# A change to a kernel

A Trainium2 kernel in raw Bass. Each change is traced through the code before it is run; then its result is given, and at the end why.

## The inputs

From the reference program:

~~~python
D_MODEL = 1024
BATCH = 1
SEQ = 256
DEPTH = 2
D_FF = 2816
NORM_EPS = 1e-6
N_BRANCH = 3
RW_HEADS = 8
RW_HEAD_DIM = 64
RW_WIDTH = RW_HEADS * RW_HEAD_DIM
RW_DECAY_RANK = 64
RW_ICL_RANK = 64
RW_VRES_RANK = 32
RW_GATE_RANK = 128
RW_GN_EPS = 64e-5
CV_CHANNELS = 512
CONV_TAPS = 31
CV_LN_EPS = 1e-5
MLA_HEADS = 8
MLA_Q_RANK = 384
MLA_KV_RANK = 256
MLA_NOPE = 64
MLA_ROPE = 32
MLA_QK = MLA_NOPE + MLA_ROPE
MLA_V = 64
ROPE_THETA = 10000.0
Q_BLOCK = 128
RW_COLS = 3 * RW_WIDTH + 2 * RW_DECAY_RANK + 2 * RW_ICL_RANK + RW_GATE_RANK
CV_COLS = 2 * CV_CHANNELS
MLA_COLS = MLA_Q_RANK + MLA_KV_RANK + MLA_ROPE
GATE_COLS = N_BRANCH * D_MODEL
N_IN = RW_COLS + CV_COLS + MLA_COLS + GATE_COLS
kernel_name = 'hybrid_rwkv7_conformer_mla_encoder'
~~~

The reference program's inputs, by name, type and shape:

~~~text
x: float32 [1, 256, 1024]
positions: int32 [1, 256]
norm_ffn1: float32 [2, 1024]
ffn1_w1: float32 [2, 1024, 2816]
ffn1_w3: float32 [2, 1024, 2816]
ffn1_w2: float32 [2, 2816, 1024]
norm_mix: float32 [2, 1024]
w_in: float32 [2, 1024, 6688]
rw_mu: float32 [2, 1920]
rw_w0: float32 [2, 2, 512]
rw_w_up: float32 [2, 2, 64, 512]
rw_a0: float32 [2, 2, 512]
rw_a_up: float32 [2, 2, 64, 512]
rw_g_up: float32 [2, 128, 512]
rw_k_k: float32 [2, 512]
rw_k_a: float32 [2, 512]
rw_r_k: float32 [2, 8, 64]
rw_v0: float32 [1, 512]
rw_v_down: float32 [1, 1024, 32]
rw_v_up: float32 [1, 32, 512]
rw_gn_g: float32 [2, 512]
rw_gn_b: float32 [2, 512]
rw_w_branch: float32 [2, 512, 1024]
cv_dw_w: float32 [2, 31, 512]
cv_dw_b: float32 [2, 512]
cv_ln_g: float32 [2, 512]
cv_ln_b: float32 [2, 512]
cv_w_branch: float32 [2, 512, 1024]
mla_q_norm: float32 [2, 384]
mla_w_uq: float32 [2, 384, 768]
mla_kv_norm: float32 [2, 256]
mla_w_ukv: float32 [2, 256, 1024]
mla_qk_q_g: float32 [2, 96]
mla_qk_k_g: float32 [2, 96]
mla_w_branch: float32 [2, 512, 1024]
w_o: float32 [2, 1024, 1024]
norm_ffn2: float32 [2, 1024]
ffn2_w1: float32 [2, 1024, 2816]
ffn2_w3: float32 [2, 1024, 2816]
ffn2_w2: float32 [2, 2816, 1024]
~~~

## The kernel

This version passes the check below. Parts that the changes do not touch are left out, as marked.

~~~python
import numpy as np
from contextlib import ExitStack
import concourse.bass as bass
import concourse.mybir as mybir
F = mybir.dt.float32
R = mybir.dt.float32r
BF = mybir.dt.bfloat16
ALU = mybir.AluOpType
ACT = mybir.ActivationFunctionType
AX = mybir.AxisListType
P = 128
D = 1024
S = 256
DEPTH = 2
FF = 2816
KC = D // P
NFF = FF // P
NT = S // P
# ... lines 19 to 23 left out
RC = RW // P
# ... lines 25 to 45 left out
RAW, HL = 3, 3
# ... lines 47 to 53 left out
BRANCH_ORDER = (2, 1, 0)
# ... lines 55 to 125 left out
    sc = np.ones((P, 2, S))
    sc[:, 0, ::C] = 0
    sc[:, 1, C - 1::C] = 0
    put("scan", sc)
    freq = 10000.0 ** (-np.arange(0, ROPE, 2) / ROPE)
    f = np.zeros((P, 1))
    f[:, 0] = np.tile(freq, 2 * P // ROPE)
    put("freq", f)
    put("eps", np.tile(np.array([NORM_EPS, GN_EPS, LN_EPS, 0.0]), (P, 1)))
    return c, masks
PIECES = KC
PAIRS = RC
FILL_A = {"latent squares": 12, "latents normed": 24, "squares": 20, "inverse": 10, "turned": 12, "scored": 20}
for _p in range(PAIRS):
    FILL_A.update({("pair", _p): 8, ("turned pair", _p): 6, ("mixed pair", _p): 9 + _p % 2})
FILL_R = {"key sums": 6, "decay": 8, "nu": 5, "values": 13}
for _d in range(2):
    FILL_R.update({("kr", _d): (14, 4)[_d], ("tk", _d): (4, 6)[_d], ("pairs", _d, 0): (5, 12)[_d],
                   ("pairs", _d, 1): (6, 14)[_d], ("x", _d): (4, 20)[_d], ("o", _d): (3, 16)[_d]})
    FILL_R.update({("state", _d, i): n for i, n in enumerate(((2, 4, 4), (10, 8, 6))[_d])})
# ... lines 146 to 151 stand in the diff
        self.pieces, self.done = 0, 0
    def at(self, point, lag=0):
        assert self.points.pop(0) == point, point
        self.pieces += self.plan[point]
        while self.done < self.pieces // self.unit - lag:
            next(self.work)
            self.done += 1
    def finish(self):
        assert not self.points
        while self.done < self.pieces // self.unit:
            next(self.work)
            self.done += 1
class Steps:
    def __init__(self, sem, name, known):
        self.sem, self.name, self.known = sem, name, known
        self.now, self.n, self.layer = {}, 0, 0
    def mark(self, key):
        self.n += 1
        assert key not in self.now, key
        self.now[key] = self.n
        return self.sem, 1
    def at(self, key):
        if self.known is None:
            return self.sem, 1
        total, values = self.known[self.name]
        return self.sem, self.layer * total + values[key]
    def counted(self):
        return self.n, self.now
def program(nc, x, pos, stream, vecs, cst_in, msk_in, lora, wuq_in, wukv_in, out, known):
    ctx = ExitStack()
    with ctx:
# ... lines 183 to 199 left out
        gs = sb("gs", [P, 2, S])
# ... lines 201 to 213 left out
        banks = ctx.enter_context(nc.psum_tensor("banks", [P, 8, 512], F))
        bank = [banks[:, i, :] for i in range(8)]
# ... lines 216 to 230 left out
        merged = view(4 * Q1, KC, S)
# ... lines 232 to 289 left out
        def cc(name, n, at=0, rows=P):
# ... lines 291 to 308 left out
        tile_used = sem("tile_used")
# ... lines 310 to 319 left out
        vec = Steps(sem("vector_step"), "vec", known)
        act = Steps(sem("scalar_step"), "act", known)
        ten = Steps(sem("tensor_step"), "ten", known)
        poo = Steps(sem("pool_step"), "poo", known)
# ... lines 324 to 327 left out
        def layers(eng):
            loop = eng.Fori(0, DEPTH)
            L = loop.__enter__()
            for steps in (vec, act, ten, poo):
# ... lines 332 to 349 left out
                sp.wait_ge(vec.sem, 1 if known is None else (DEPTH - 1) * known["vec"][0] +
                           known["vec"][1][("residual", 1, m)])
# ... lines 352 to 354 left out
        def _(pool):
# ... lines 356 to 358 left out
            def first_norm(base):
                for c in range(1, KC - 1):
# ... lines 361 to 364 left out
                    nc.gpsimd.tensor_tensor(fsq[:, 0, :], fsq[:, 0, :], fsq[:, c, :], ALU.add).then_inc(first_sums, 1)
            def norm(i):
                for c in range(1, KC - 1):
                    pool.wait_ge(*act.at(("squares", i, c)))
                    if c > 1:
                        pool.wait_ge(*poo.at(("sums", i, c - 1)))
                    settled(pool)
                    nc.gpsimd.tensor_tensor(fsq[:, 0, :], fsq[:, 0, :], fsq[:, c, :], ALU.add)\
                        .then_inc(*poo.mark(("sums", i, c)))
# ... lines 374 to 376 left out
            pool.wait_ge(*vec.at(("g lo", 0, 2)))
# ... lines 378 to 385 left out
            for c in range(KC):
                nc.gpsimd.tensor_tensor(fsq[:, c, :], xT[:, c, :], rstd[:, 1, :], ALU.mult)\
                    .then_inc(*poo.mark(("x normed", c)))
            pool.wait_ge(*vec.at(("h lo", KC - 1)))
            settled(pool)
            nc.gpsimd.memset(upad[:, :, 0:HALF], 0.0).then_inc(*poo.mark("pad left"))
            nc.gpsimd.memset(upad[:, :, HALF + S:], 0.0).then_inc(*poo.mark("pad right"))
            pool.wait_ge(*act.at("cv mean"))
            settled(pool)
            for c in range(RC):
                nc.gpsimd.tensor_tensor(cvo[:, c, :], cvo[:, c, :], cv_st[:, 0, :], ALU.subtract)\
                    .then_inc(*poo.mark(("cv centred", c)))
            pool.wait_ge(*vec.at("cv inverse"))
            pool.wait_ge(*act.at("cv squares"))
            pool.wait_ge(*poo.at(("cv centred", RC - 1)))
            settled(pool)
            for c in range(RC):
                nc.gpsimd.tensor_tensor(cvo[:, c, :], cvo[:, c, :], cv_st[:, 1, :], ALU.mult)\
                    .then_inc(*poo.mark(("cv normed", c)))
            for c in range(RC):
                pool.wait_ge(*act.at(("cv weighted", c)))
                settled(pool)
                nc.gpsimd.tensor_tensor(cvo[:, c, :], cvo[:, c, :], cv_sq[:, c, :], ALU.mult)\
                    .then_inc(*poo.mark(("cv act", c)))
            for c in range(RC):
                pool.wait_ge(*act.at(("u hi", 1, c)))
                pool.wait_ge(*poo.at(("cv act", c)))
                settled(pool)
                nc.gpsimd.tensor_tensor(c_lo[:, c, :], cvo[:, c, :], c_hi[:, c, :].bitcast(F), ALU.subtract)\
                    .then_inc(*poo.mark(("u", 1, c)))
            norm(2)
            pool.wait_ge(*vec.at(("hx lo", 2, KC - 1)))
# ... lines 418 to 426 left out
        def _(pe):
            TE = nc.tensor
            def products(o, wh, wl, hi, lo, first, last, **kw):
                TE.matmul(o, wh, hi, start=first, stop=False, **kw)
                TE.matmul(o, wh, lo, start=False, stop=False, **kw)
                return TE.matmul(o, wl, hi, start=False, stop=last, **kw)
            def col_tile(n, slot, o, hi, lo):
                pe.wait_ge(lo_ready, n + 1 + RAW)
                for k in range(KC):
                    last = products(o, whi[:, slot, k * P:(k + 1) * P], wlo[:, slot, k * P:(k + 1) * P],
                                    hi[:, k, :], lo[:, k, :], k == 0, k == KC - 1)
                last.then_inc(tile_used, 1)
            def first_tiles(part, hi, lo, tiles):
                for n, _, _, _ in tiles:
                    pe.wait_ge(lo_ready, n + 1 + RAW)
                for k in range(KC):
                    pe.wait_ge(*part(k))
                    for n, slot, o, clear in tiles:
                        last = products(o, whi[:, slot, k * P:(k + 1) * P], wlo[:, slot, k * P:(k + 1) * P],
                                        hi[:, k, :], lo[:, k, :], k == 0 and clear, k == KC - 1,
# ... lines 447 to 454 left out
            def norm(i):
# ... lines 456 to 459 left out
                else:
                    pe.wait_ge(*act.at(("squares", i, KC - 1)))
                    pe.wait_ge(*poo.at(("sums", i, KC - 2)))
# ... lines 463 to 465 left out
            def ffn(f, tile0):
                t0 = L * TILES + tile0
                first_tiles((lambda k: (first_lo, L * KC + (k + 1))) if f == 0 else (lambda k: vec.at(("hx lo", 2, k))),
# ... lines 469 to 478 left out
                for b in range(KC * NFF):
# ... lines 480 to 483 left out
                    if m == 0:
                        pe.wait_ge(*vec.at(("g lo", f, j)))
# ... lines 486 to 496 left out
            first_tiles(lambda k: vec.at(("hx lo", 1, k)), hx_hi, hx_lo,
# ... lines 498 to 502 left out
            def tile_pieces(n, o):
                pe.wait_ge(lo_ready, L * TILES + n + 1 + RAW)
                for k in range(KC):
                    if n == T_CV:
                        pe.wait_ge(*vec.at(("h lo", k)))
                    last = products(o, whi[:, n % HL, k * P:(k + 1) * P], wlo[:, n % HL, k * P:(k + 1) * P],
                                    h_hi[:, k, :], h_lo[:, k, :], k == 0, k == KC - 1)
                    if k == KC - 1:
                        last.then_inc(tile_used, 1)
                    yield
            def fill_a():
                for n in range(T_CV, T_BR):
                    if n < T_RW:
                        c, e = (n - T_CV) // 2, (n - T_CV) % 2
                        if c >= 2 and e == 0:
                            pe.wait_ge(*vec.at(("glu", c - 2)))
                        yield from tile_pieces(n, bank[6 + c % 2][:, e * S:(e + 1) * S])
                    else:
                        i = n - T_RW
                        if i < 2:
                            pe.wait_ge(*vec.at(("glu", RC - 2 + i)))
                        else:
                            pe.wait_ge(*act.at(("column", n - 2)))
# ... lines 526 to 534 stand in the diff
                        if late:
                            pe.wait_ge(*vec.at(("merge", BRANCH_ORDER[back // KC], back % KC)))
                            yield from tile_pieces(gates + e, bank[bank0 + (c + e) % nb][:, S:2 * S])
                    pe.wait_ge(lo_ready, L * TILES + y + 1 + RAW)
                    for e in range(2):
# ... lines 540 to 548 stand in the diff
                            if e == 1 and k == RC - 1:
                                last.then_inc(tile_used, 1)
                            yield
                    if not late:
                        for e in range(2):
                            yield from tile_pieces(gates + e, bank[bank0 + (c + e) % nb][:, S:2 * S])
            def fill_r():
                pe.wait_ge(*act.at(("column", T_VD - 1)))
# ... lines 557 to 563 stand in the diff
            fa.at("latent squares")
            pe.wait_ge(*act.at("latent squares"))
            for a, b, o in ((0, QC, 0), (QC, QC + KVC, S)):
                for c in range(a, b):
                    m = TE.matmul(bank[0][:, o:o + S], cc("ones", P), sq_lat[:, c, :], start=c == a, stop=c == b - 1)
            m.then_inc(*ten.mark("latent norms"))
            fa.at("latents normed")
            pe.wait_ge(*vec.at("latents normed"))
            pe.wait_ge(uk_in, L * 32 + 32)
            for j in range(PAIRS):
                for c in range(KVC):
                    m = TE.matmul(bank[2 + j // 2][:, (j % 2) * S:(j % 2 + 1) * S], wukv[:, c, j * P:(j + 1) * P],
                                  lat[:, QC + c, :], start=c == 0, stop=c == KVC - 1)
                if j % 2:
                    m.then_inc(*ten.mark(("k", j // 2)))
            for j in range(2):
                for c in range(QC):
                    m = TE.matmul(bank[0][:, j * S:(j + 1) * S], wuq[:, c, RW + j * P:RW + (j + 1) * P], lat[:, c, :],
                                  start=c == 0, stop=c == QC - 1)
# ... lines 583 to 592 left out
            m.then_inc(*ten.mark("k turned"))
# ... lines 594 to 598 left out
            fa.at("squares")
# ... lines 600 to 611 left out
            fa.at("inverse")
# ... lines 613 to 634 left out
            m.then_inc(*ten.mark("q turned"))
# ... lines 636 to 640 left out
            fa.at("turned")
# ... lines 642 to 676 left out
            fa.at("scored")
            for p in range(PAIRS):
                if p + 1 < PAIRS:
                    scores(p + 1)
                fa.at(("pair", p))
                turn(p)
                fa.at(("turned pair", p))
                mix(p)
                fa.at(("mixed pair", p))
# ... lines 686 to 710 left out
            for d in range(2):
# ... lines 712 to 765 left out
                for q in QUADS:
# ... lines 767 to 769 left out
                    order = [(*m, t, e) for t in range(NT) for i in range(2) for m in members(q)[i::2]
                             for e in range(2)]
                    for x, h, r, j, t, e in order:
# ... lines 773 to 775 left out
                    for x, h, r, j, t, e in order:
# ... lines 777 to 780 left out
                    for x, h, r, j, t, e in order:
# ... lines 782 to 786 left out
                    m.then_inc(*ten.mark(("turned pairs", d, q)))
# ... lines 788 to 867 left out
                if d == 0:
                    pe.wait_ge(*act.at(("sw", 1)))
                    lora(1, 1, (2, 5))
                    pe.wait_ge(*vec.at(("conv", *CONV_TAPS[-1][::-1])))
# ... lines 872 to 929 left out
            pe.wait_ge(*vec.at(("merge", 0, KC - 3)))
            first_tiles(lambda k: vec.at(("m lo", k)), m_hi, m_lo,
                        [(L * TILES + T_WO + e, (T_WO + e) % HL, bank[4 + e][:, 0:S], True) for e in range(2)])
            for c in range(2, KC):
                pe.wait_ge(*vec.at(("x mixed", c - 4) if c >= 4 else ("merge", 0, KC - 4 + c)))
# ... lines 935 to 943 left out
        def _(sc):
            SE = nc.scalar
            def hi(L, m):
                sc.wait_ge(raw_in[m % RAW], (L * (TILES // RAW) + (m // RAW + 1)) * 16)
                sc.wait_ge(tile_used, L * TILES + (m + 1))
                SE.copy(whi[:, m % HL, :], raw[:, m % RAW, :]).then_inc(hi_ready, 1)
# ... lines 950 to 953 left out
            for m in range(HL):
                hi(0, m)
            for c in range(KC):
                SE.activation(fsq[:, c, :], xT[:, c, :], ACT.Square).then_inc(first_squares, 1)
            SE.preload_act_table(ACT.Sigmoid)
            loop, L = layers(sc)
            def used(n):
                sc.wait_ge(tile_used, L * TILES + n + 1 + HL)
            def chunk(i, c):
# ... lines 963 to 968 left out
                sc.wait_ge(*vec.at(("residual", 0, c) if i == 1 else ("x mixed", c)))
                SE.mul(hx_hi[:, c, :], xT[:, c, :], vv("norm_mix" if i == 1 else "norm_ffn2", c))\
                    .then_inc(*act.mark(("hx hi", i, c)))
                SE.activation(fsq[:, c, :], xT[:, c, :], ACT.Square).then_inc(*act.mark(("squares", i, c)))
            def root(i):
# ... lines 974 to 977 left out
                SE.preload_act_table(ACT.Sigmoid)
            def ffn(f, tile0):
                def sig(j):
                    sc.wait_ge(*vec.at(("ab", f, j)))
                    SE.activation(g_s[:, j % 2, :], ab[:, j % 3, 0, :], ACT.Sigmoid).then_inc(*act.mark(("sig", f, j)))
                def g_round(j):
                    sc.wait_ge(*vec.at(("glu", f, j)))
                    SE.copy(gg[:, j, 0, :], g_f[:, j % 2, :]).then_inc(*act.mark(("g hi", f, j)))
                for j in range(NFF):
                    hi(L, tile0 + 2 * j + HL)
                    if j > 1:
                        sig(j - 1)
                    hi(L, tile0 + 2 * j + 1 + HL)
# ... lines 991 to 997 left out
                for n in range(NFF):
                    hi(L, tile0 + 2 * NFF + n + HL)
                    if n in DOWN_ENDS:
                        chunk(1 if f == 0 else 0, DOWN_ENDS.index(n))
                    if f == 0 and n == ROPE_AT + 11:
# ... lines 1003 to 1006 left out
                        SE.preload_act_table(ACT.Sigmoid)
            def h_round(c):
                sc.wait_ge(*poo.at(("x normed", c)))
                SE.mul(h_hi[:, c, :], fsq[:, c, :], vv("norm_mix", c)).then_inc(*act.mark(("h hi", c)))
            ffn(0, T_FFN1)
            hi(L, T_MLA + HL)
            root(1)
            hi(L, T_MLA + 1 + HL)
            hi(L, T_MLA + 2 + HL)
            for a, b in ((0, 2), (2, 5), (5, KC)):
                for c in range(a, b):
                    h_round(c)
                hi(L, T_MLA + (3 if a == 0 else 4 if a == 2 else 5) + HL)
            def fill_a():
                for n in range(T_CV, T_BR):
                    src = bank[6 + (n - T_RW) % 2]
                    used(n)
                    if n < T_RW:
                        if (n - T_CV) % 2:
                            c = (n - T_CV) // 2
                            if c >= 2:
                                sc.wait_ge(*vec.at(("glu", c - 2)))
                            SE.activation(gs[:, c % 2, :], bank[6 + c % 2][:, S:2 * S], ACT.Sigmoid)\
                                .then_inc(*act.mark(("column", n)))
                    elif n < T_VD:
                        i = n - T_RW
                        sc.wait_ge(*(vec.at(("mixed", i - 4) if i >= 4 else "pp edges")))
                        SE.copy(pp[:, i % 4, 1:S + 1], src[:, 0:S])
                        SE.mul(pt[:, i % 4, :], src[:, 0:S], mus[:, 0, i:i + 1]).then_inc(*act.mark(("column", n)))
                    else:
                        sc.wait_ge(*vec.at(("mixed", N_RW - 1)))
                        SE.copy(wag[0:32, 3, :], src[0:32, 0:S]).then_inc(*act.mark(("column", n)))
                    hi(L, n + HL)
                    yield
            def branch_tiles(order, b, bank0, nb):
# ... lines 1042 to 1047 stand in the diff
                    yield
                    for e in range(2):
                        back = KC * order + c + e - 2
                        if back >= 0:
                            sc.wait_ge(*vec.at(("merge", BRANCH_ORDER[back // KC], back % KC)))
                        else:
                            sc.wait_ge(*vec.at(("glu", RC + back)))
                        used(n + 2 if order == 2 else n + 1 + e)
                        SE.activation(gs[:, e, :], bank[bank0 + (c + e) % nb][:, S:2 * S], ACT.Sigmoid)\
                            .then_inc(*act.mark(("gate", b, c + e)))
                        if order < 2 or e == 1:
                            hi(L, n + 1 + e + HL)
                        if order == 2 and c + e >= 2:
                            m_round(c + e - 2)
                        yield
            def m_round(c):
                sc.wait_ge(*vec.at(("merge", 0, c)))
                SE.copy(m_hi[:, c, :], merged[:, c, :]).then_inc(*act.mark(("m hi", c)))
            def fill_r():
                yield from branch_tiles(0, 2, 6, 2)
                yield from branch_tiles(1, 1, 6, 2)
            fa = Filling(FILL_A, fill_a(), PIECES)
# ... lines 1070 to 1074 left out
            fa.at("latent squares")
# ... lines 1076 to 1079 left out
            fa.at("latents normed")
# ... lines 1081 to 1098 left out
            SE.preload_act_table(ACT.Sqrt)
            fa.at("squares")
            sc.wait_ge(*ten.at("sums"))
            SE.activation(rn8[0:2 * SUMS, 0, :], bank[0][0:2 * SUMS, 0:S], ACT.Sqrt, bias=cc("eps", 1, 0, 2 * SUMS),
                          scale=1.0 / QK).then_inc(*act.mark("rms"))
            SE.preload_act_table(ACT.Exp)
            fa.at("inverse")
            fa.at("turned")
            def exps(p):
                sc.wait_ge(*ten.at(("scores", p)))
                sc.wait_ge(*vec.at(("max", p)))
                if p >= 2:
                    sc.wait_ge(*ten.at(("probT", p - 2, 1)))
                for i in range(2 * NT):
                    e, t = i // NT, i % NT
                    SE.activation(prob[p % 2][:, e, t, :], bank[e][:, t * S:(t + 1) * S], ACT.Exp,
                                  bias=mx[:, p % 2, i:i + 1], scale=SCALE, accum_out=mx[:, p % 2, 4 + i:5 + i])\
                        .then_inc(*act.mark(("exp", p, i)))
            def u_round(j):
# ... lines 1118 to 1142 stand in the diff
            SE.preload_act_table(ACT.Sqrt)
            sc.wait_ge(*ten.at("key sums"))
            SE.activation(rn_rw[0:H, 0, :], bank[4][0:H, 0:S], ACT.Sqrt).then_inc(*act.mark("key rms"))
            SE.preload_act_table(ACT.Sigmoid)
            fr.at("key sums")
            def sw(d, two_banks):
                sc.wait_ge(*ten.at(("lora", d, 0)))
                for c in range(RC):
                    m = SE.activation(tA[:, c, :], bank[two_banks[c // 2]][:, (c % 2) * S:(c % 2 + 1) * S], ACT.Sigmoid,
                                      bias=vv("w0", d * RC + c))
                m.then_inc(*act.mark(("sw", d)))
            def icl(d, two_banks):
                sc.wait_ge(*ten.at(("lora", d, 1)))
                for c in range(RC):
                    m = SE.activation(tB[:, c, :], bank[two_banks[c // 2]][:, (c % 2) * S:(c % 2 + 1) * S], ACT.Sigmoid,
                                      bias=vv("a0", d * RC + c))
                m.then_inc(*act.mark(("icl", d)))
            def exps_of(d):
# ... lines 1161 to 1171 left out
            for d in range(2):
                if d == 0:
# ... lines 1174 to 1177 left out
                    for c in range(RC):
                        m = SE.activation(nu[:, c, :], bank[4 + c // 2][:, (c % 2) * S:(c % 2 + 1) * S], ACT.Sigmoid,
                                          bias=vv("v0", c))
                    m.then_inc(*act.mark("nu"))
                    SE.activation(wag[:, 2, :], wag[:, 2, :], ACT.Sigmoid).then_inc(*act.mark("wag gate"))
                    fr.at("nu")
                if d == 0:
                    exps_of(0)
                    ends(0)
                    SE.preload_act_table(ACT.Sigmoid)
# ... lines 1188 to 1198 left out
                if d:
                    for c in range(RC):
                        sc.wait_ge(*poo.at(("cv normed", c)))
                        SE.activation(cv_sq[:, c, :], cvo[:, c, :], ACT.Sigmoid, bias=vv("ln_b", c), scale=vv("ln_g", c))\
# ... lines 1203 to 1208 left out
                if d:
                    for c in range(RC):
                        sc.wait_ge(*poo.at(("cv act", c)))
                        SE.copy(c_hi[:, c, :], cvo[:, c, :]).then_inc(*act.mark(("u hi", 1, c)))
# ... lines 1213 to 1235 left out
                if d == 0:
                    sc.wait_ge(*poo.at(("cv centred", RC - 1)))
                    SE.activation(cv_sq, cvo, ACT.Square).then_inc(*act.mark("cv squares"))
                fr.at(("state", d, 2))
                if d == 0:
# ... lines 1241 to 1245 left out
                    SE.preload_act_table(ACT.Sigmoid)
# ... lines 1247 to 1253 left out
            SE.preload_act_table(ACT.Sigmoid)
            fr.at("gn sums")
            used(T_BR + RC + KC - 1)
            for c in range(RC):
                sc.wait_ge(*vec.at(("rw out", c)))
                SE.copy(u_hi[:, c, :], osum[:, c, :]).then_inc(*act.mark(("u hi", 0, c)))
# ... lines 1260 to 1263 left out
            for c in range(KC):
                hi(L, T_WO + c + HL)
                chunk(2, c)
            ffn(1, T_FFN2)
            for n in range(T_END, TILES):
                hi(L, n + HL)
            loop.__exit__(None, None, None)
        @block.vector
        def _(ve):
            V = nc.vector
            TT, TS, STT = V.tensor_tensor, V.tensor_scalar, V.scalar_tensor_tensor
            def lo(L, m):
                ve.wait_ge(hi_ready, L * TILES + (m + 1))
                TT(wlo[:, m % HL, :], raw[:, m % RAW, :], whi[:, m % HL, :].bitcast(F), ALU.subtract)\
                    .then_inc(lo_ready, 1)
            for i in range(RAW):
                V.memset(gs[:, 0, i:i + 1], 0.0).then_inc(lo_ready, 1)
# ... lines 1281 to 1286 left out
            for m in range(HL):
                lo(0, m)
# ... lines 1289 to 1291 left out
            TS(mus[:, 0, :], mu, -1.0, 1.0, ALU.mult, ALU.add)
            TS(mus[:, 1, :], mu, 0.5, None, ALU.mult)
            def used(n):
                ve.wait_ge(tile_used, L * TILES + n + 1 + HL)
            def hx_rest(i, c):
# ... lines 1297 to 1300 left out
                else:
                    ve.wait_ge(*act.at(("hx hi", i, c)))
                m = STT(hx_lo[:, c, :], xT[:, c, :], vv(w, c), hx_hi[:, c, :].bitcast(F), ALU.mult, ALU.subtract)
                m.then_inc(*((first_lo, 1) if i == 0 else vec.mark(("hx lo", i, c))))
# ... lines 1305 to 1308 left out
            def angles():
# ... lines 1310 to 1319 left out
                yield
                last()
                step(V.tensor_scalar(ang[:, 0, :], ang[:, 2, :], cc("freq", 1), None, ALU.mult))
                yield
                last()
                step(V.tensor_scalar(ang[:, 3, :], ang[:, 0, :], 1.0 / (2 * np.pi), MAGIC, ALU.mult, ALU.add))
                yield
                last()
                step(V.tensor_scalar(ang[:, 3, :], ang[:, 3, :], MAGIC, None, ALU.subtract))
                yield
                for part in TWO_PI:
                    last()
                    step(V.tensor_scalar(ang[:, 2, :], ang[:, 3, :], -part, None, ALU.mult))
                    yield
                    last()
                    step(V.tensor_tensor(ang[:, 0, :], ang[:, 0, :], ang[:, 2, :], ALU.add))
                    yield
                last()
                step(V.tensor_scalar(ang[:, 1, :], ang[:, 0, :], float(np.pi / 2), None, ALU.add))
                yield
                last()
                step(V.tensor_scalar(ang[:, 3, :], ang[:, 1, :], float(np.pi), float(-2 * np.pi), ALU.is_gt, ALU.mult))
                yield
                last()
                step(V.tensor_tensor(ang[:, 1, :], ang[:, 1, :], ang[:, 3, :], ALU.add))
                yield
# ... lines 1346 to 1348 left out
                yield
            def ffn(f, tile0):
                def scaled(j):
                    used(tile0 + 2 * j + 1)
# ... lines 1353 to 1359 left out
                def g_rest(j):
                    ve.wait_ge(*act.at(("g hi", f, j)))
                    TT(gg[:, j, 1, :], g_f[:, j % 2, :], gg[:, j, 0, :].bitcast(F), ALU.subtract)\
                        .then_inc(*vec.mark(("g lo", f, j)))
                for j in range(NFF):
                    if j > 1:
                        scaled(j - 1)
                    lo(L, tile0 + 2 * j + HL)
                    if j > 1:
                        glu(j - 1)
                    lo(L, tile0 + 2 * j + 1 + HL)
# ... lines 1371 to 1380 left out
                for n in range(NFF):
                    c = DOWN_ENDS.index(n) if n in DOWN_ENDS else None
                    if c is not None:
                        if ((c + 1) * NFF) % KC:
                            ve.wait_ge(*ten.at(("down", f, c)))
                        else:
                            used(tile0 + 2 * NFF + n)
                        STT(xT[:, c, :], bank[6 + c % 2][:, 0:S], 0.5, xT[:, c, :], ALU.mult, ALU.add)\
                            .then_inc(*vec.mark(("half residual", f, c)))
                        ve.wait_ge(*vec.at(("half residual", f, c)))
                        STT(xT[:, c, :], bank[6 + c % 2][:, S:2 * S], 0.5, xT[:, c, :], ALU.mult, ALU.add)\
                            .then_inc(*vec.mark(("residual", f, c)))
                    lo(L, tile0 + 2 * NFF + n + HL)
# ... lines 1394 to 1399 left out
            def latent(i):
                used(T_MLA + i)
                TT(lat[:, i, :] if i < QC + KVC else rope_in, bank[i][:, 0:S], rstd[:, 1, :], ALU.mult)\
                    .then_inc(*vec.mark(("latent", i)))
            def h_rest(c):
                ve.wait_ge(*act.at(("h hi", c)))
                STT(h_lo[:, c, :], fsq[:, c, :], vv("norm_mix", c), h_hi[:, c, :].bitcast(F), ALU.mult, ALU.subtract)\
                    .then_inc(*vec.mark(("h lo", c)))
            ffn(0, T_FFN1)
            lo(L, T_MLA + HL)
            root(1)
            lo(L, T_MLA + 1 + HL)
            latent(0)
            latent(1)
            lo(L, T_MLA + 2 + HL)
            latent(2)
            for i, a, b in ((3, 0, 2), (4, 2, 5), (5, 5, KC)):
                for c in range(a, b):
                    h_rest(c)
                lo(L, T_MLA + i + HL)
# ... lines 1420 to 1422 left out
            def shift_mix(i):
# ... lines 1424 to 1427 left out
                TT(nb[:, c, :], pp[:, c, 0:S], pp[:, c, 2:S + 2], ALU.add).then_inc(*vec.mark(("sum", i)))
                ve.wait_ge(*vec.at(("sum", i)))
                STT(dst[:, c, :], nb[:, c, :], mus[:, 1, i:i + 1], pt[:, c, :], ALU.mult, ALU.add)\
                    .then_inc(*vec.mark(("mixed", i)))
            def fill_a():
                for n in range(T_CV, T_BR):
                    if T_RW <= n < T_VD:
                        shift_mix(n - T_RW)
                    lo(L, n + HL)
                    if n < T_RW and (n - T_CV) % 2:
                        c = (n - T_CV) // 2
                        ve.wait_ge(*act.at(("column", n)))
                        ve.wait_ge(*poo.at("pad right"))
                        TT(upad[:, RC - 1 - c, HALF:HALF + S], gs[:, c % 2, :], bank[6 + c % 2][:, 0:S], ALU.mult)\
                            .then_inc(*vec.mark(("glu", c)))
                    if n >= T_RW:
                        conv(2)
                    yield
            def branch_tiles(order, b, bank0, nb):
# ... lines 1447 to 1452 stand in the diff
                    yield
                    for e in range(2):
                        ve.wait_ge(*act.at(("gate", b, c + e)))
                        y = bank[bank0 + (c + e) % nb][:, 0:S]
                        if order == 0:
                            if c + e == 0:
                                ve.wait_ge(*vec.at(("mixed", N_RW - 1)))
                            TT(merged[:, c + e, :], gs[:, e, :], y, ALU.mult).then_inc(*vec.mark(("merge", b, c + e)))
                        else:
                            TT(gs[:, e, :], gs[:, e, :], y, ALU.mult).then_inc(*vec.mark(("gated", b, c + e)))
                            ve.wait_ge(*vec.at(("gated", b, c + e)))
                            TT(merged[:, c + e, :], merged[:, c + e, :], gs[:, e, :], ALU.add)\
                                .then_inc(*vec.mark(("merge", b, c + e)))
                        if order < 2 or e == 1:
                            lo(L, n + 1 + e + HL)
                        if order == 2 and c + e >= 2:
                            m_rest(c + e - 2)
                        yield
            def fill_r():
                yield from branch_tiles(0, 2, 6, 2)
                yield from branch_tiles(1, 1, 6, 2)
            def m_rest(c):
                ve.wait_ge(*act.at(("m hi", c)))
                TT(m_lo[:, c, :], merged[:, c, :], m_hi[:, c, :].bitcast(F), ALU.subtract)\
                    .then_inc(*vec.mark(("m lo", c)))
            taps = list(CONV_TAPS)
            def conv(count):
                for t, c in [taps.pop(0) for _ in range(min(count, len(taps)))]:
                    src = upad[:, RC - 1 - c, t:t + S]
                    if t == 0:
                        ve.wait_ge(*vec.at(("glu", c)))
                        m = TS(cvo[:, c, :], src, vv("cv_w", c * TAPS), vv("cv_b", c), ALU.mult, ALU.add)
                    else:
                        ve.wait_ge(*vec.at(("conv", c, t - 1)))
                        m = STT(cvo[:, c, :], src, vv("cv_w", c * TAPS + t), cvo[:, c, :], ALU.mult, ALU.add)
                    m.then_inc(*vec.mark(("conv", c, t)))
            fa = Filling(FILL_A, fill_a(), PIECES)
            fr = Filling(FILL_R, fill_r(), PIECES)
            fa.at("latent squares")
# ... lines 1492 to 1499 left out
            fa.at("latents normed")
# ... lines 1501 to 1505 left out
            conv(16)
            ve.wait_ge(*ten.at("k turned"))
# ... lines 1508 to 1510 left out
            TT(kr0, kr0, krt, ALU.add).then_inc(*vec.mark("k rotated"))
            fa.at("squares")
            conv(8)
            ve.wait_ge(*act.at("rms"))
            V.reciprocal(rn8[0:2 * SUMS, 0, :], rn8[0:2 * SUMS, 0, :]).then_inc(*vec.mark("inverse"))
            fa.at("inverse")
            conv(4)
# ... lines 1518 to 1528 left out
            ve.wait_ge(*ten.at("q turned"))
# ... lines 1530 to 1532 left out
            TT(qr, qr, qrt, ALU.add).then_inc(*vec.mark("q rotated"))
# ... lines 1534 to 1537 left out
            fa.at("turned")
            def pair_max(p):
                ve.wait_ge(*ten.at(("scores", p)))
                if p >= 2:
                    ve.wait_ge(*vec.at(("prob", p - 2)))
                V.reduce_max(mx[:, p % 2, 0:4], banks[:, 0:2, :].rearrange("p e (t k) -> p (e t) k", t=NT), AX.X)\
                    .then_inc(*vec.mark(("rawmax", p)))
                ve.wait_ge(*vec.at(("rawmax", p)))
                TS(mx[:, p % 2, 0:4], mx[:, p % 2, 0:4], -SCALE, None, ALU.mult).then_inc(*vec.mark(("max", p)))
            def pair_probs(p):
                ve.wait_ge(*act.at(("exp", p, 3)))
                V.reciprocal(mx[:, p % 2, 4:8], mx[:, p % 2, 4:8]).then_inc(*vec.mark(("invsum", p)))
                ve.wait_ge(*vec.at(("invsum", p)))
                a = prob[p % 2].rearrange("p e t k -> p (e t) k")
                TT(a, a, mx[:, p % 2, 4:8].unsqueeze(2).broadcast_to([P, 4, S]), ALU.mult).then_inc(*vec.mark(("prob", p)))
            def u_rest(j):
                ve.wait_ge(*act.at(("u hi", 2, j)))
                TT(u_lo[:, j, :], bank[4 + j % 2][:, 0:S], u_hi[:, j, :].bitcast(F), ALU.subtract)\
                    .then_inc(*vec.mark(("u", 2, j)))
# ... lines 1557 to 1573 stand in the diff
            TS(rn_rw[0:H, 0, :], rn_rw[0:H, 0, :], 1e-12, None, ALU.max).then_inc(*vec.mark("key floor"))
            ve.wait_ge(*vec.at("key floor"))
            V.reciprocal(rn_rw[0:H, 0, :], rn_rw[0:H, 0, :]).then_inc(*vec.mark("key inverse"))
            fr.at("key sums")
            kr_kk = kr[:, :, :, 0, :].rearrange("p c t (e n) -> p (c t) e n", e=2)[:, :, ::-1, :]
            by_chunks = lambda a: a.rearrange("p c (t e n) -> p (c t) e n", e=2, t=NT)
            kr_r = kr[:, :, :, 1, :]
            by_tile = lambda a: a.rearrange("p c (t q) -> p c t q", t=NT)
            def decays(d):
                ve.wait_ge(*act.at(("sw", d)))
                for c in range(RC):
                    m_, s_, o_ = cc("scan", S, d * S), tA[:, c, :], tC_[:, c, :]
                    if d:
                        m_, s_, o_ = (a[:, ::-1] for a in (m_, s_, o_))
                    m = V.tensor_tensor_scan(o_, m_, s_, 0.0, ALU.mult, ALU.add)
                m.then_inc(*vec.mark(("scan", d)))
                ve.wait_ge(*vec.at(("scan", d)))
                TT(tD, tC_, tA, ALU.subtract).then_inc(*vec.mark(("before", d)))
            def products_kk(d):
# ... lines 1593 to 1596 left out
            def rates(d):
# ... lines 1598 to 1601 left out
                for c in range(RC):
                    m = TS(kt[:, c, :], tB[:, c, :], -1.0, vv("k_a", c), ALU.add, ALU.mult)
                m.then_inc(*vec.mark(("ka", d)))
            def keys(d):
# ... lines 1606 to 1608 left out
                STT(kdir(d), kt, 1.0, k_, ALU.add, ALU.mult).then_inc(*vec.mark(("kdir", d)))
# ... lines 1610 to 1613 left out
            for d in range(2):
                if d == 0:
# ... lines 1616 to 1627 left out
                    STT(v_, v_diff, vv("keep"), v_, ALU.mult, ALU.add).then_inc(*vec.mark("values"))
# ... lines 1629 to 1648 left out
                for q in QUADS:
# ... lines 1650 to 1656 left out
                    ve.wait_ge(*ten.at(("turned pairs", d, q)))
# ... lines 1658 to 1660 left out
                    TT(mn[:, 1, quad].rearrange("p (e j) t n -> p e (j t) n", e=2),
                       banks[:, 4:6, S:2 * S].rearrange("p e (x n) -> p e x n", n=C),
                       m1[:, 1:2, :].unsqueeze(1).broadcast_to([P, 2, 4, C]), ALU.mult).then_inc(*vec.mark(("m1", d, q)))
                    TT(g2[:, quad].rearrange("p x t i n -> p x t (i n)"),
                       banks[:, 0:4, S:2 * S].rearrange("p x (t n) -> p x t n", t=NT), tm, ALU.mult)\
                        .then_inc(*vec.mark(("g2", d, q)))
                    mn4 = mn[:, :, quad].rearrange("p i x t n -> p i (x t) n")
                    ve.wait_ge(*vec.at(("m0", d, q)))
                    ve.wait_ge(*vec.at(("m1", d, q)))
                    TT(mn4, mn4, one.unsqueeze(1).unsqueeze(1).broadcast_to([P, 2, 4 * NT, C]), ALU.add)\
                        .then_inc(*vec.mark(("mn", d, q, 0)))
                    fr.at(("pairs", d, q))
                for lv in range(1, LEVELS):
                    o = LEV + (d * (LEVELS - 1) + lv - 1) * C
                    mask = msk[:, o:o + C].unsqueeze(1).broadcast_to([P, 4 * NT, C])
                    for q in QUADS:
                        ve.wait_ge(*ten.at(("z", d, q, lv)))
                        TT(zz[:, 4 * q:4 * q + 4].rearrange("p x t n -> p (x t) n"),
# ... lines 1679 to 1685 stand in the diff
                        ve.wait_ge(*vec.at("first difference"))
                        STT(vfirst[:, :, :], v_diff, vv("first"), vfirst[:, :, :], ALU.mult, ALU.add)\
                            .then_inc(*vec.mark("first values"))
                    elif lv == 3:
                        TT(kds, kds, kk, ALU.add).then_inc(*vec.mark("kds"))
                    elif lv == 4:
                        ve.wait_ge(*vec.at("kds"))
                        for c in range(RC):
                            m = STT(kds[:, c, :], kds[:, c, :], vv("r_k", c), r_[:, c, :], ALU.mult, ALU.mult)
                        m.then_inc(*vec.mark("bonus terms"))
                    for q in QUADS:
                        ve.wait_ge(*ten.at(("mz", d, q, lv)))
                        m4 = mn[:, :, 4 * q:4 * q + 4].rearrange("p i x t n -> p i (x t n)")
                        TT(m4, m4, banks[:, 3 * q + 1:3 * q + 3, :], ALU.subtract)\
                            .then_inc(*vec.mark(("mn", d, q, lv)))
                if d == 0:
                    conv(len(taps))
                fr.at(("x", d))
                if d == 0:
                    ve.wait_ge(*vec.at(("conv", *CONV_TAPS[-1][::-1])))
                for q in QUADS:
# ... lines 1707 to 1714 left out
                    else:
                        TT(w, w, half(1), ALU.add).then_inc(*vec.mark(("o", d, q)))
# ... lines 1717 to 1741 left out
                for g in range(2):
                    o = osum[:, 2 * g:2 * g + 2, a:z]
                    m = TT(o, o, bank[2 + g][:, :].rearrange("p (j t) -> p j t", j=2)[:, :, a:z], ALU.add)
# ... lines 1745 to 1767 left out
            for i in range(RC + 3):
# ... lines 1769 to 1772 left out
                if 0 <= i - 1 < RC:
                    c = i - 1
                    ve.wait_ge(*vec.at(("gn normed", c)))
                    STT(osum[:, c, :], osum[:, c, :], vv("gn_b", c), tC_[:, c, :], ALU.add, ALU.add)\
# ... lines 1777 to 1783 left out
                if i >= 3:
                    c = i - 3
                    ve.wait_ge(*act.at(("u hi", 0, c)))
# ... lines 1787 to 1793 left out
            for c in range(KC):
                used(T_WO + c)
                TT(xT[:, c, :], xT[:, c, :], bank[4 + c % 4][:, 0:S], ALU.add).then_inc(*vec.mark(("x mixed", c)))
                if c:
                    hx_rest(2, c - 1)
                lo(L, T_WO + c + HL)
            hx_rest(2, KC - 1)
            ffn(1, T_FFN2)
            for n in range(T_END, TILES):
                lo(L, n + HL)
            loop.__exit__(None, None, None)
    return {s.name: s.counted() for s in (vec, act, ten, poo)}
def laid_out(inputs):
# ... lines 1807 to 1815 left out
    for l in range(DEPTH):
# ... lines 1817 to 1820 left out
            for j in range(NFF):
                T[t0 + 2 * j], T[t0 + 2 * j + 1] = col(w1, j * P), col(w3, j * P)
            down = w2.reshape(NFF, P, KC, P).transpose(2, 0, 1, 3).reshape(NFF, KC, P, P)
            T[t0 + 2 * NFF:t0 + 3 * NFF] = down.transpose(0, 2, 1, 3).reshape(NFF, P, D)
        w_in = a["w_in"][l]
        for i in range(N_RW):
            T[T_RW + i] = col(w_in, i * P)
        vd = np.zeros((D, P), f)
        vd[:, :32] = a["rw_v_down"][r]
        T[T_VD] = col(vd, 0)
        m0 = RW_COLS + CV_COLS
        for i in range(QC + KVC):
            T[T_MLA + i] = col(w_in, m0 + i * P)
        T[T_MLA + QC + KVC] = col(np.tile(w_in[:, m0 + QR + KVR:m0 + MLA_COLS], (1, P // ROPE)), 0)
        for c in range(RC):
            T[T_CV + 2 * c] = col(w_in, RW_COLS + c * P)
            T[T_CV + 2 * c + 1] = col(w_in, RW_COLS + CV + c * P)
        for order, b in enumerate(BRANCH_ORDER):
            t0 = T_BR + order * (RC + KC)
# ... lines 1840 to 1846 stand in the diff
        for c in range(KC):
            T[T_WO + c] = col(a["w_o"][l], c * P)
        def put(name, v, at=0):
            v = v.reshape(-1, P).T if v.size % P == 0 else np.pad(v, (0, P - v.size))[:, None]
            vecs[l, :, VEC[name] + at:VEC[name] + at + v.shape[1]] = v
        for name in ("norm_ffn1", "norm_mix", "norm_ffn2"):
            put(name, a[name][l])
        put("mu", a["rw_mu"][l])
        for d in range(2):
            put("w0", a["rw_w0"][l, d], d * RC)
            put("a0", a["rw_a0"][l, d], d * RC)
            lora[l, d * HD:(d + 1) * HD, 0:RW] = a["rw_w_up"][l, d]
            lora[l, d * HD:(d + 1) * HD, RW:2 * RW] = a["rw_a_up"][l, d]
        for name, src in (("k_k", "rw_k_k"), ("k_a", "rw_k_a"), ("gn_g", "rw_gn_g"), ("gn_b", "rw_gn_b"),
                          ("cv_b", "cv_dw_b"), ("ln_g", "cv_ln_g"), ("ln_b", "cv_ln_b"), ("q_norm", "mla_q_norm"),
                          ("kv_norm", "mla_kv_norm")):
            put(name, a[src][l])
        for name, src in (("qk_q", "mla_qk_q_g"), ("qk_k", "mla_qk_k_g")):
            put(name + "_n", np.tile(a[src][l][:NOPE], P // NOPE))
# ... lines 1866 to 1899 left out
~~~

## The check

Each version is built for the chip and then run in the instruction-level simulator with its race detector on. The run must end, and the outputs must be finite and agree with the reference within bounds. A version can fail by a data race, a semaphore race, a deadlock, NaN or inf, wrong values, a read of memory that it has not written, or a refusal by the build. The simulator fills memory that was never written with NaN and refuses most reads of bytes that still belong to an earlier tile.

## Change 1, to the kernel above

~~~diff
--- before.py
+++ after.py
@@ -146,6 +146,8 @@
 FILL_R.update({"sums over": 8, "gn sums": 10})
 assert sum(FILL_A.values()) == PIECES * (T_BR - T_CV)
 assert sum(FILL_R.values()) == PIECES * 2 * (RC + KC)
+def gates_first(order, c):
+    return order == 2 or (order == 1 and c == 0)
 class Filling:
     def __init__(self, plan, work, unit):
         self.plan, self.work, self.unit, self.points = plan, work, unit, list(plan)
@@ -526,9 +528,9 @@
                         yield from tile_pieces(n, bank[6 + i % 2][:, 0:S])
             def branch_pieces(order, b, bank0, nb, hi, lo):
                 t0 = T_BR + order * (RC + KC)
-                late = order == 2
                 for c in range(0, KC, 2):
                     n = t0 + 3 * (c // 2)
+                    late = gates_first(order, c)
                     y, gates = (n + 2, n) if late else (n, n + 1)
                     for e in range(2):
                         back = KC * order + c + e - nb
@@ -540,9 +542,11 @@
                         back = KC * order + c + e - nb
                         if back >= 0 and not late:
                             pe.wait_ge(*vec.at(("merge", BRANCH_ORDER[back // KC], back % KC)))
+                        if late and order == 1:
+                            pe.wait_ge(*act.at(("gate", b, c + e)))
                         for k in range(RC):
                             if late and c + e == 0:
-                                pe.wait_ge(*vec.at(("u", b, k)))
+                                pe.wait_ge(*(vec if b == 0 else poo).at(("u", b, k)))
                             w = slice((RC * e + k) * P, (RC * e + k + 1) * P)
                             last = products(bank[bank0 + (c + e) % nb][:, 0:S], whi[:, y % HL, w], wlo[:, y % HL, w],
                                             hi[:, k, :], lo[:, k, :], k == 0, k == RC - 1)
@@ -557,7 +561,6 @@
                 pe.wait_ge(*act.at(("column", T_VD)))
                 pe.wait_ge(*vec.at(("u", 2, RC - 1)))
                 yield from branch_pieces(0, 2, 6, 2, u_hi, u_lo)
-                pe.wait_ge(*poo.at(("u", 1, RC - 1)))
                 yield from branch_pieces(1, 1, 6, 2, c_hi, c_lo)
             fa = Filling(FILL_A, fill_a(), 1)
             fr = Filling(FILL_R, fill_r(), 1)
@@ -1042,6 +1045,17 @@
                 t0 = T_BR + order * (RC + KC)
                 for c in range(0, KC, 2):
                     n = t0 + 3 * (c // 2)
+                    if order == 1 and c == 0:
+                        for e in range(2):
+                            sc.wait_ge(*vec.at(("merge", BRANCH_ORDER[0], KC - 2 + e)))
+                            used(n + e)
+                            SE.activation(gs[:, e, :], bank[bank0 + e][:, S:2 * S], ACT.Sigmoid)\
+                                .then_inc(*act.mark(("gate", b, e)))
+                            hi(L, n + e + HL)
+                            yield
+                        hi(L, n + 2 + HL)
+                        yield
+                        continue
                     hi(L, n + HL)
                     if order == 2:
                         hi(L, n + 1 + HL)
@@ -1118,25 +1132,25 @@
                 sc.wait_ge(*ten.at(("attended", j)))
                 SE.copy(u_hi[:, j, :], bank[4 + j % 2][:, 0:S]).then_inc(*act.mark(("u hi", 2, j)))
             exps(0)
-            fa.at("scored", 1)
+            fa.at("scored")
             for p in range(PAIRS):
                 if p + 1 < PAIRS:
                     exps(p + 1)
-                fa.at(("pair", p), 1)
+                fa.at(("pair", p))
                 if p >= 2:
                     sc.wait_ge(*ten.at(("attended", p - 2)))
                 for e in range(2):
                     sc.wait_ge(*ten.at(("probT", p, e)))
                     SE.copy(probT[p % 2][:, e, :, :], bank[2 + e][:, :].rearrange("p (b t) -> p b t", b=2))\
                         .then_inc(*act.mark(("probT", p, e)))
-                fa.at(("turned pair", p), 1)
+                fa.at(("turned pair", p))
                 if p == PAIRS - 1:
                     for c in range(RC):
                         sc.wait_ge(*vec.at(("mixed", RC + c)))
                         m = SE.activation(tA[:, c, :], k_[:, c, :], ACT.Square, scale=vv("k_k", c))
                     m.then_inc(*act.mark("key squares"))
                 u_round(p)
-                fa.at(("mixed pair", p), 1)
+                fa.at(("mixed pair", p))
             fa.finish()
             sc.wait_ge(*vec.at(("mixed", N_RW - 1)))
             SE.activation(wag[:, 0, :], wag[:, 0, :], ACT.Tanh).then_inc(*act.mark("wag"))
@@ -1447,6 +1461,21 @@
                 t0 = T_BR + order * (RC + KC)
                 for c in range(0, KC, 2):
                     n = t0 + 3 * (c // 2)
+                    if order == 1 and c == 0:
+                        for e in range(2):
+                            lo(L, n + e + HL)
+                            yield
+                        used(n + 2)
+                        for e in range(2):
+                            ve.wait_ge(*act.at(("gate", b, e)))
+                            TT(gs[:, e, :], gs[:, e, :], bank[bank0 + e][:, 0:S], ALU.mult)\
+                                .then_inc(*vec.mark(("gated", b, e)))
+                            ve.wait_ge(*vec.at(("gated", b, e)))
+                            TT(merged[:, e, :], merged[:, e, :], gs[:, e, :], ALU.add)\
+                                .then_inc(*vec.mark(("merge", b, e)))
+                        lo(L, n + 2 + HL)
+                        yield
+                        continue
                     lo(L, n + HL)
                     if order == 2:
                         lo(L, n + 1 + HL)
@@ -1557,17 +1586,17 @@
             conv(6)
             pair_max(0)
             pair_probs(0)
-            fa.at("scored", 1)
+            fa.at("scored")
             for p in range(PAIRS):
                 if p + 1 < PAIRS:
                     pair_max(p + 1)
-                fa.at(("pair", p), 1)
+                conv(8)
+                fa.at(("pair", p))
                 if p + 1 < PAIRS:
                     pair_probs(p + 1)
-                fa.at(("turned pair", p), 1)
+                fa.at(("turned pair", p))
                 u_rest(p)
-                fa.at(("mixed pair", p), 1)
-                conv(4)
+                fa.at(("mixed pair", p))
             fa.finish()
             TT(v_diff, vfirst[:, :, :], v_, ALU.subtract).then_inc(*vec.mark("v difference"))
             ve.wait_ge(*act.at("key rms"))
@@ -1679,7 +1708,7 @@
                            bank[3 * q].rearrange("p (x n) -> p x n", n=C), mask, ALU.mult)\
                             .then_inc(*vec.mark(("z", d, q, lv)))
                     if d == 0:
-                        conv(4)
+                        conv(1)
                     elif lv == 1:
                         TT(v_diff, v_, vfirst[:, :, :], ALU.subtract).then_inc(*vec.mark("first difference"))
                     elif lv == 2:
@@ -1840,7 +1869,7 @@
             w = a[("rw_w_branch", "cv_w_branch", "mla_w_branch")[b]][l]
             for c in range(0, KC, 2):
                 n = t0 + 3 * (c // 2)
-                y, gates = (n + 2, n) if order == 2 else (n, n + 1)
+                y, gates = (n + 2, n) if gates_first(order, c) else (n, n + 1)
                 T[y] = np.concatenate([col(w, c * P), col(w, (c + 1) * P)], 1)
                 for e in range(2):
                     T[gates + e] = col(w_in, m0 + MLA_COLS + b * D + (c + e) * P)
~~~

### Trace

1. Hunks, in order.
- `gates_first(order, c)` is new: true for order 2, and for order 1 at c = 0.
- `branch_pieces` (PE): `late` is set per c. New waits are on `("gate", b, c + e)` and on `("u", b, k)` from `poo` when b is not 0. PSUM banks 6 and 7, tile slots `whi`/`wlo`.
- `fill_r` (PE): the single wait on `("u", 1, RC - 1)` goes.
- `branch_tiles` (ACT): special case for order 1, c = 0; `gs`, banks 6/7, `tile_used`, `hi_ready`.
- ACT and Vector: lag 1 becomes 0 at the `fa` points from "scored" on.
- `branch_tiles` (Vector): special case; `gs`, `merged`, `lo_ready`.
- Convolution: `conv(8)` before each pair point replaces `conv(4)` after it; `conv(1)` replaces `conv(4)` in the level loop.
- `laid_out`: tile order follows `gates_first`.

2. Weight layout. Order 1 has t0 = T_BR + 12. At c = 0, n = t0: `laid_out` puts gates at n and n+1 and the branch tile at n+2. PE computes `y, gates = (n + 2, n)` from the same function. At c = 2, n = t0+3, both give y = n, gates = n+1. Does PE consume in tile order? It runs `tile_pieces(gates + e)` for n and n+1, then y = n+2. Each last product increments `tile_used`, so the counts match the indices. Layout and consumption agree.

3. Generator lengths. PE at c = 0: two gate tiles of KC = 8 pieces, then 2 × RC = 8 pieces of y: 24, as before. ACT: one yield per e, then one after `hi(L, n + 2 + HL)`: 3. Vector: two after `lo`, one at the end: 3. `continue` skips the rest of the body. The Filling totals are kept: 192 pieces, 24 items.

4. PSUM at the entry. Gates e = 0 go to `bank[6][:, S:2 * S]`, which shares a bank with what Vector read for branch 2, column 6. The late path waits for `("merge", BRANCH_ORDER[back // KC], back % KC)`. With back = 8 + e − 2 = 6 + e this is `("merge", 2, 6 + e)`. Those merges come after both the gate read and the product read of bank 6 + e. The bank is free.

5. Does the y write meet ACT's gate read? ACT now reads bank 6 after only `used(n + e)`, whereas order 2 waits for n+2. PE's y for e = 0 writes `bank[6][:, 0:S]`. The PSUM page of the Trainium skill says a TensorE write and a ScalarE read of one bank × quadrant collide even at disjoint columns. PE has `pe.wait_ge(*act.at(("gate", b, c + e)))` before the k loop: gate(1,0) guards bank 6 and gate(1,1) guards bank 7. ACT marks those on the activations themselves. While ACT reads bank 6, PE may be writing bank 7, a different bank. The `first_mm` of y clears bits in bank 6 only after the gate group has finished. That new wait line closes it.

6. Exit. Vector does `used(n + 2)` and then reads `bank[bank0 + e][:, 0:S]`, when both y halves are complete. At c = 2, PE's y e = 0 has back = 8, so it waits for `("merge", 1, 0)`; e = 1 waits for `("merge", 1, 1)`. ACT's gate there likewise waits for merge (1,0) and (1,1) before rewriting `gs`. Both buffers are released before reuse.

7. `gs` and `merged`. ACT writes `gs[:, e, :]` after `("merge", 2, 6 + e)`, the last reader of that slot. Vector waits for `("gate", b, e)`, marks "gated", waits for it, then adds into `merged`. Keys (1,0) and (1,1) are marked once for each of gate, gated and merge, so the `assert key not in self.now` holds.

8. The removed wait. Who writes `c_hi` and `c_lo` before y? Pool waits for ACT's `("u hi", 1, c)` and then marks `("u", 1, c)` on writing `c_lo`. PE waits per k with `(vec if b == 0 else poo)`, so b = 1 takes `poo`, the engine that marks that key. Having passed k = 3 at e = 0, e = 1 needs nothing more. The gates read only `h_hi`/`h_lo`, which order 2 still reads later. Order 2 has b = 0 and keeps `vec`.

9. Slots. ACT's `hi(L, n + e + HL)` waits for `tile_used` of tile n + e and overwrites its slot; Vector's `lo` follows `hi_ready`. The order of m stays n+3, n+4, n+5, so `hi_ready` and `lo_ready` keep their counts.

10. Could PE and ACT deadlock? Running FILL_R: 32 after "values"; 78 after state (0,2); kr 82, tk 88, pairs (1,0) 100, pairs (1,1) 114, x 134. Gate tiles are pieces 97–104 and 105–112; y begins at 113, inside pairs (1,1). ACT's items 12 and 13 run when the count reaches 104 and 112, also at pairs (1,1). So PE there waits for gate(1,0) from ACT's point of the same name. ACT's gate needs `used(n)`, from piece 104, already issued, and `("merge", 2, 6)` and `("merge", 2, 7)`, Vector items 10 and 11, reached at 88 (tk) and 96 (pairs (1,0)). No cycle arises inside the point. Whether ACT must first get something PE makes after its own pairs (1,1) point lies in left-out lines.
Pieces 117–120 of y and piece 121, which waits for merge (1,0), are at x 1; Vector item 14 runs at 120, the same point. The old code had the like: piece 125 waited for merge (1,1) of item 14 there.
The Pool wait moved from piece 97 to 113, which is later and only relaxes ACT's "u hi" chain.

11. Lag removal. FILL_A: 98 pieces at "scored", so 12 items instead of 11; by the end 192 and 24 items, and `finish` has none left. Item k waits for PE's tile k, whose 8(k+1) pieces PE has issued by the same point. PE's tile n needs `lo` from item n − 3 and `("column", n - 2)`, both earlier. Does PE before a point need ACT or Vector after it? `scores(p + 1)` needs the previous pair's exps and max, which precede pair p; `turn(p)` needs `pair_probs(p)`, done after pair p − 1; `mix(p)` needs the probT copies, which come before ("turned pair", p) on ACT, as `mix` comes after it on PE. The order is the same on all three engines.

12. Convolution. Could `conv(8)` wait for an unmarked glu? `("glu", 3)` is marked in item 7, at 64 pieces; "turned" stands at 78, so all four precede it. Each tap waits for its predecessor, from one ordered list; `min(count, len(taps))` and `conv(len(taps))` still finish the list before x 0. Count: 16+8+4+6, 32 in the fills, 32 in the pairs = 98 of 124, the rest in d = 0. Some taps now write `cvo` a little earlier in the attention part. What memory `cvo` shares is left out; the old code was already far into `cvo` there.

13. Weighing. No visible race, value error or illegal operand was found. The riskiest new access is PE's y write to bank 6 beside ACT's gate read, closed by the `("gate", b, c + e)` wait. What remains is the same-point wait of PE on ACT at pairs (1,1), and the memory under `cvo`, both in unseen lines. The forecast is that it passes, with deadlock the likeliest alternative.

Verdict before the run: it passes the check (chance of passing: 78 in 100).

### Result

The version passed the check. It also gave the right result on a Trainium2 chip.

## Why change 1 passed

A near version failed with a data race:

~~~text
PsumBankConflict: PSUM bank conflict (core 0): PE WRITE(banks) and the earlier Activation READ(banks) both use PSUM bank 6, partitions 0-31, and nothing orders them: the earlier instruction is Activation instruction #356 and engine PE is only synchronized with Activation instructions through #355.
Prior Instruction I-10219 : ACT Activation wait:S[tile_used]>=R[Activation_tmp_10216] out=[dt.float32@gs_set:[[512, 128], [1, 256]]] in=[dt.float32@banks_set+3328:[[4096, 128], [1, 256]], 0, 1, 0] func=ActivationFunctionType.Sigmoid  update:S[scalar_step]++1
[cut]
~~~

From that version to this one:

~~~diff
--- before.py
+++ after.py
@@ -543,4 +543,6 @@
                         if back >= 0 and not late:
                             pe.wait_ge(*vec.at(("merge", BRANCH_ORDER[back // KC], back % KC)))
+                        if late and order == 1:
+                            pe.wait_ge(*act.at(("gate", b, c + e)))
                         for k in range(RC):
                             if late and c + e == 0:
~~~

The riskiest place is PE's product for order 1, c = 0. ACT reads the gate from `bank[6][:, S:2 * S]` once `used(n + e)` is met, while PE goes on to write `bank[6][:, 0:S]`. The columns are disjoint, but the Trainium skill's PSUM page says that a TensorE write and a ScalarE read of one bank × quadrant collide all the same, and the message applies that rule.

`pe.wait_ge(*act.at(("gate", b, c + e)))` orders the pair; it is the only thing the near version lacks. Its message names a Sigmoid that waits on `tile_used`, writes `gs_set` and reads `banks_set+3328`. Since 3328 = 6 · 512 + 256, that is column 256 of bank 6: likely gate (1, 0). PE was synchronized only through #355 and the read is #356. The PE instruction is not printed; likely it is the first product into bank 6.

Elsewhere other lines protect the bank. In order 2 ACT waits for `used(n + 2)`, after the product. In gate-last groups with `back >= 0` the product waits for an earlier `"merge"`, which follows the gate read.

The trace in hindsight. The forecast was right. Step 5 decided it: it names the bank shared by ACT's read and PE's write and the wait that orders them. The recount agrees: 98 pieces at "scored", 192 at the end; 88, 100, 114 and 134 in FILL_R; y at pieces 113 to 120; 34 + 32 + 32 = 98 printed taps. Steps 10, 11 and 12 rested partly on left-out lines: what ACT needs before pairs (1, 1), the body of `scores`, and the memory under `cvo`. The passing run settles the deadlock doubt and the `cvo` doubt for the simulator; the chip run gave the right result.

To carry over. When a gate tile is moved ahead of the product that shares its PSUM bank, check that either the product waits for the activation's read or the activation waits until the product is done. Disjoint columns do not separate the two.
